# A change to a kernel

A Trainium2 kernel in raw Bass. Each change is traced through the code before it is run; then its result is given, and at the end why.

## The inputs

From the reference program:

~~~python
D_MODEL = 1024
BATCH = 1
SEQ = 256
DEPTH = 1
DEC_BATCH = 8
DEC_SEQ = 16
PAST_LEN = 128
CHUNK = 64
HEAD_DIM = 64
N_HEADS_A = D_MODEL // (2 * HEAD_DIM)
N_HEADS_B = D_MODEL // (2 * HEAD_DIM)
IDX_HEADS = 8
IDX_DIM = 32
TOPK_MAX = 256
QBLK = 128
BAND_PREV = 8
BAND_PAST = BAND_PREV * CHUNK
BAND_W = BAND_PAST + CHUNK
REL_CLIP = 128
PEER_HEADS = 8
PEER_DQ = 256
N_KEYS = 128
N_EXPERTS = N_KEYS * N_KEYS
PEER_TOPK = 16
PEER_BLK = 128
ROPE_THETA = 10000.0
EPS = 1e-6
NEG = -1e30
COL_SIZES = (N_HEADS_A * HEAD_DIM, N_HEADS_A * HEAD_DIM, N_HEADS_A * HEAD_DIM,
             IDX_HEADS * IDX_DIM, IDX_DIM, IDX_HEADS,
             N_HEADS_B * HEAD_DIM, N_HEADS_B * HEAD_DIM, N_HEADS_B * HEAD_DIM,
             2 * D_MODEL)
D_IN = sum(COL_SIZES)
kernel_name = 'chunk_hybrid_dsa_band_peer_step'
_drawn_inputs = setup_inputs
def setup_inputs(seed: int = 0) -> dict:
    key = jax.random.key(seed)
    ks = jax.random.split(key, 24)
    f32 = jnp.float32
    band_rows = min(BAND_PAST, PAST_LEN)
    wa = N_HEADS_A * HEAD_DIM
    wb = N_HEADS_B * HEAD_DIM
    def nrm(k, shape, scale):
        return jax.random.normal(k, shape, f32) * scale
    def gain(k, n):
        return 1.0 + 0.05 * jax.random.normal(k, (DEPTH, n), f32)
    return {
        'x_prompt': nrm(ks[0], (BATCH, SEQ, D_MODEL), 1.0),
        'x_sample': nrm(ks[1], (DEC_BATCH, DEC_SEQ, D_MODEL), 1.0),
        'cache_a_k': nrm(ks[2], (DEPTH, DEC_BATCH, PAST_LEN, N_HEADS_A, HEAD_DIM), 1.0),
        'cache_a_v': nrm(ks[3], (DEPTH, DEC_BATCH, PAST_LEN, N_HEADS_A, HEAD_DIM), 1.0),
        'cache_a_ik': nrm(ks[4], (DEPTH, DEC_BATCH, PAST_LEN, IDX_DIM), 1.0),
        'cache_b_k': nrm(ks[5], (DEPTH, DEC_BATCH, band_rows, N_HEADS_B, HEAD_DIM), 1.0),
        'cache_b_v': nrm(ks[6], (DEPTH, DEC_BATCH, band_rows, N_HEADS_B, HEAD_DIM), 1.0),
        'g_attn': gain(ks[7], D_MODEL),
        'w_in': nrm(ks[8], (DEPTH, D_MODEL, D_IN), D_MODEL ** -0.5),
        'g_qa': gain(ks[9], HEAD_DIM),
        'g_ka': gain(ks[10], HEAD_DIM),
        'g_ik': gain(ks[11], IDX_DIM),
        'g_qb': gain(ks[12], HEAD_DIM),
        'g_kb': gain(ks[13], HEAD_DIM),
        'rel_bias': nrm(ks[14], (DEPTH, N_HEADS_B, 2 * REL_CLIP + 1), 0.1),
        'w_br_a': nrm(ks[15], (DEPTH, wa, D_MODEL), wa ** -0.5),
        'w_br_b': nrm(ks[16], (DEPTH, wb, D_MODEL), wb ** -0.5),
        'w_out': nrm(ks[17], (DEPTH, D_MODEL, D_MODEL), D_MODEL ** -0.5),
        'g_ffn': gain(ks[18], D_MODEL),
        'w_pq': nrm(ks[19], (DEPTH, D_MODEL, PEER_HEADS * PEER_DQ), D_MODEL ** -0.5),
        'peer_c1': nrm(ks[20], (DEPTH, N_KEYS, PEER_DQ // 2), (PEER_DQ // 2) ** -0.5),
        'peer_c2': nrm(ks[21], (DEPTH, N_KEYS, PEER_DQ // 2), (PEER_DQ // 2) ** -0.5),
        'peer_u': nrm(ks[22], (DEPTH, N_EXPERTS, D_MODEL), D_MODEL ** -0.5),
        'peer_v': nrm(ks[23], (DEPTH, N_EXPERTS, D_MODEL), PEER_HEADS ** -0.5),
    }
def setup_inputs(seed=0):
    import zlib
    import numpy as np
    out = dict(_drawn_inputs(seed))
    spreads = {}
    factors = {'g_qa': 3.381, 'g_qb': 4.853, 'rel_bias': 3.209}
    for name, (base, spread) in spreads.items():
        noise = np.random.default_rng([zlib.crc32(name.encode()), seed]).standard_normal(out[name].shape)
        drawn = base * np.exp(spread * noise) if base else spread * noise
        out[name] = __import__('jax').numpy.asarray(drawn.astype(out[name].dtype))
    for name, factor in factors.items():
        out[name] = (out[name] * factor).astype(out[name].dtype)
    return out
~~~

## The kernel

This version passes the check below. Parts that the changes do not touch are left out, as marked.

~~~python
from contextlib import ExitStack
import numpy as np
import concourse.bass as bass
from concourse import mybir
F32 = mybir.dt.float32
U32 = mybir.dt.uint32
ALU = mybir.AluOpType
ACT = mybir.ActivationFunctionType
AX = mybir.AxisListType.X
P = 128
D = 1024
DC = D // P
TILES = 3
SAMPLE = 2
NTOK = TILES * P
STREAMS, NEW, PAST = 8, 16, 128
HEADS, HD = 8, 64
PAIRS = HEADS // 2
IH, ID = 8, 32
CHUNK = 64
REL = 128
PEER_H, PEER_K, NKEYS, DQ = 8, 16, 128, 256
SLOTS = PEER_H * PEER_K
EPS = 1e-6
NEG = -1e30
TAKEN = -3e38
PAD = -2e30
BQ_COL = 1832
GATE_COL = 3368
GROUPS = [("aq", 0, 512), ("ak", 512, 512), ("ix", 1536, 296), ("av", 1024, 512),
          ("bq", BQ_COL, 512), ("bk", BQ_COL + 512, 512), ("bv", BQ_COL + 1024, 512)]
GROUPS += [(f"gate{n}", GATE_COL + 512 * n, 512) for n in range(4)]
NG = len(GROUPS)
SEEN = [128, 256, 256]
SELECT = [64, 64, 36]
ROWS = 6
STEP = 4
STEPS = SLOTS // STEP
U_ROWS = TILES * SLOTS
BLOCKS = 128
VBLOCKS = 4
TOKENS = 4
TGROUPS = P // TOKENS
QH, QG, QS = 2, 4, 32
EXT = 384
class Group:
    def __init__(self, name, tiles, qkv, hT, qk, tmp, merged, merge_tmp, gates, oT, h2T, pqT, scores, trans, accum, iqT,
                 ix, ikrep, loads, w0):
        self.name, self.tiles, self.n, self.w0 = name, tiles, len(tiles), w0
        self.qkv, self.hT, self.qk, self.tmp, self.merged, self.merge_tmp = qkv, hT, qk, tmp, merged, merge_tmp
        self.gates, self.oT, self.pqT, self.scores, self.trans, self.accum = gates, oT, pqT, scores, trans, accum
        self.iqT, self.ix, self.ikrep, self.h2T, self.loads = iqT, ix, ikrep, h2T, loads
PROJ = [5, 6, 8, 9, 10, 12, 13]
GATES = [46, 47, 49, 50]
NORM = [p + 2 for p in PROJ]
AT = dict(heads_a=18, index=19, select=23, score_a=[24, 25, 26, 27], soft_a=28, values_a=[31, 32, 33, 34],
          heads_b=29, score_b=[35, 36, 37, 38], soft_b=39, values_b=[42, 43, 44, 45], branch=51, merge=53,
          out=[54, 55], scale=56, h2=57)
FIRST = -9
QUERY = dict(prompt=[-8, -4, -3, 1, 3], sample=[57, 59, 61, 63])
def query_at(group, n, part, lag=0):
    at = QUERY[group][n]
    return at if at < 0 else at + part + lag
QUERY_STEPS = dict(prompt=[(0, 0, 1), (0, 1, 2), (1, 0, 2), (2, 0, 2), (3, 0, 2)],
                   sample=[(q, 0, 1) for q in range(4)])
ROUTE = [[(-7, -5, -3), (0, 1, 2), (5, 5, 6), (7, 7, 8)], [(m, m, m + 1) for m in (9, 11, 13, 15)],
         [(m, m, m + 1) for m in (61, 63, 65, 67)]]
LAST = dict(out=-7, x1=-6, h2=-4)
DENSE = [(47, 48, 3), (66, 69, 4)]
def dense_at(t, g):
    return DENSE[t][1] + g // DENSE[t][2]
GATES_INDEX = [1, 1]
GATES_HEADS = [2, 2, 1, 1]
def build(nc, i, o):
    with ExitStack() as ctx:
        def sb(name, shape, dt=F32):
            return ctx.enter_context(nc.sbuf_tensor(name, shape, dt))
        def psum(name, shape):
            return ctx.enter_context(nc.psum_tensor(name, shape, F32))
        sems, counts = {}, {}
        def S(name):
            if name not in sems:
                sems[name] = ctx.enter_context(nc.semaphore(name))
                counts[name] = 0
            return sems[name]
        def signal(ins, name):
            ins.then_inc(S(name), 1)
            counts[name] += 1
        def chain(eng, ins, name):
            signal(ins, name)
            eng.wait_ge(sems[name], counts[name])
        ident = sb("ident", [P, P])
        ropet = sb("ropet", [P, 2, TILES, HD // 2])
        ropei = sb("ropei", [P, 2, TILES, ID // 2])
        gain = sb("gain", [P, D])
        hgain = sb("hgain", [P, 4, HD])
        igain = sb("igain", [P, ID])
        own = sb("own", [P, P])
        arena = sb("arena", [P, 33 * D])
        ring0 = sb("ring0", [P, 4096])
        rows_ring = sb("rows_ring", [P, ROWS * D])
        x1 = sb("x1", [P, TILES, D])
        new_bias = sb("new_bias", [P, HEADS, NEW])
        iota = sb("iota", [P, P])
        hot2 = sb("hot2", [P, 2, TOKENS * P])
        cT = sb("cT", [P, 2, P])
        rtop = sb("rtop", [P, QG, 16])
        rtopi = sb("rtopi", [P, QG, 16], U32)
        rtopf = sb("rtopf", [P, QG, 16])
        sv = sb("sv", [P, QH, PEER_K])
        si = sb("si", [P, QH, PEER_K], U32)
        sj = sb("sj", [P, QH, PEER_K], U32)
        sif = sb("sif", [P, 2, QS])
        expert = sb("expert", [P, TILES, SLOTS], U32)
        gate = sb("gate", [P, TILES, SLOTS])
        dots = sb("dots", [P, TILES, SLOTS])
        keys = sb("keys", [P, SAMPLE, 2, SLOTS])
        turned = sb("turned", [P, 3, P])
        ssx = sb("ssx", [P, 2, TILES])
        rsx = sb("rsx", [P, 2, TILES])
        ssh = sb("ssh", [P, 5, 16])
        rsh = sb("rsh", [P, 5, 16])
        mhalf = sb("mhalf", [P, 16])
        mx8 = sb("mx8", [P, 8])
        rowmax = sb("rowmax", [P, HEADS])
        rowsum = sb("rowsum", [P, HEADS])
        rowinv = sb("rowinv", [P, HEADS])
        esum = sb("esum", [P, QH])
        AK, AV, BK, BV, AQ, BQ = range(6)
        where = {"aq": AQ, "bq": BQ, "ak": AK, "av": AV, "bk": BK, "bv": BV}
        dense = [arena[:, n * BLOCKS * P:(n + 1) * BLOCKS * P].rearrange("p (b n) -> p b n", b=BLOCKS) for n in range(2)]
        shared = arena[:, 0:8448]
        bias = arena[:, 8448:10496].rearrange("p (k h c) -> p k h c", k=2, h=HEADS)
        probT = arena[:, 10496:11520].rearrange("p (s c) -> p s c", s=2)
        score = arena[:, 11520:12048].rearrange("p (t c) -> p t c", t=2)
        mask = arena[:, 12048:12560].rearrange("p (t c) -> p t c", t=2)
        ikT = arena[:, 12560:12816]
        iqTs = arena[:, 12816:13328]
        ixs = arena[:, 13328:13920].rearrange("p (t c) -> p t c", t=2)
        hT0 = arena[:, 14336:16384].rearrange("p (c n) -> p c n", c=DC)
        qkv1 = arena[:, 14336:17408]
        out0_weights = arena[:, 17408:21504]
        qk1 = arena[:, 17408:18432]
        merge_tmp1 = arena[:, 18432:19456]
        sc1 = arena[:, 19456:21504].rearrange("p (g k) -> p g k", g=16)
        hT1 = arena[:, 21504:22528].rearrange("p (c n) -> p c n", c=DC)
        prob = arena[:, 22528:24576]
        cand = arena[:, 24576:25088].rearrange("p (h k) -> p h k", h=QH)
        pick = [arena[:, 25088 + 512 * n:25600 + 512 * n].rearrange("p (h k j) -> p h k j", h=QH, k=PEER_K)
                for n in range(2)]
        ring = [ring0[:, :], arena[:, 26112:30208]]
        h2 = arena[:, 30720:33792].rearrange("p (t c) -> p t c", t=TILES)
        hot1 = [arena[:, 30720:31744].rearrange("p (s c) -> p s c", s=2), gain[:, :].rearrange("p (s c) -> p s c", s=2)]
        qkv0 = rows_ring[:, 0:6144]
        sc = [shared[:, 2048 + 2048 * n:4096 + 2048 * n].rearrange("p (g k) -> p g k", g=16) for n in range(2)] + [sc1]
        ext = shared[:, 2048:2048 + HEADS * EXT].rearrange("p (h k) -> p h k", h=HEADS)
        rbias = shared[:, 5120:5120 + HEADS * 257].rearrange("p (h k) -> p h k", h=HEADS)
        raw = shared[:, 0:2048].rearrange("p (s b c) -> p s b c", s=2, b=STREAMS)
        kcT = shared[:, 2048:4096].rearrange("p (s b c) -> p s b c", s=2, b=STREAMS)
        vc = shared[:, 4096:6144].rearrange("p (s b c) -> p s b c", s=2, b=STREAMS)
        cikT = shared[:, 4096:5120].rearrange("p (b c) -> p b c", b=STREAMS)
        QM = 9 * P
        qm = shared[:, 6144:6144 + 2 * QM].rearrange("p (s c) -> p s c", s=2)
        probs2 = h2[:, 1:3, :].rearrange("p t (h k) -> p (t h) k", h=4)
        def probs_of(G, r):
            return probs2 if G.name == "prompt" and r % 2 else probs
        cik = prob[:, 0:256].rearrange("p (b d) -> p b d", b=STREAMS)
        cikrep = prob[:, 256:1280].rearrange("p (b r d) -> p b r d", b=STREAMS, r=4)
        probs = prob[:, :].rearrange("p (h k) -> p h k", h=HEADS)
        rowbuf = rows_ring[:, :].rearrange("p (s c) -> p s c", s=ROWS)
        vblock = ring0[:, :].rearrange("p (s c) -> p s c", s=VBLOCKS)
        wide = psum("wide", [P, 4, 512])
        widef = wide[:, :, :].rearrange("p b c -> p (b c)")
        logits = widef.rearrange("p (h k) -> p h k", h=HEADS)
        trans = [psum("transA", [P, 512]), psum("transB", [P, 512])]
        accum = [psum("accumA", [P, 512]), psum("accumB", [P, 512])]
        built = [trans[0], accum[0]]
        def group(name, tiles, qkv, hT, qk, tmp, merge_tmp, gates, h2T, scores, trans, accum, loads, first_load):
            n = len(tiles)
            return Group(
                name, tiles, qkv=qkv.rearrange("p (a t c) -> p a t c", a=6, t=n),
                hT=hT, qk=qk.rearrange("p (a c n) -> p a c n", a=2, c=PAIRS), tmp=tmp,
                merged=qk.rearrange("p (t c) -> p t c", t=n), merge_tmp=merge_tmp, gates=gates,
                oT=[qkv[:, (4 + k) * n * 512:(5 + k) * n * 512].rearrange("p (c n) -> p c n", c=PAIRS) for k in range(2)],
                h2T=h2T, pqT=prob[:, 0:QG * n * P].rearrange("p (g n) -> p g n", g=QG), scores=scores, trans=trans, accum=accum,
                iqT=iqTs[:, 0:2 * n * P].rearrange("p (c n) -> p c n", c=2), ix=ixs[:, 0:n, :],
                ikrep=prob[:, 1280:1280 + n * P].rearrange("p (t r d) -> p t r d", t=n, r=4), loads=loads,
                w0=first_load)
        LOADS = [name for name, _, _ in GROUPS] + ["br_a", "br_b", "out1", "pq0", "pq1", "pq2", "pq3"]
        G0 = group("prompt", [0, 1], qkv0, hT0,
                   shared[:, 0:2048], shared[:, 0:2048], prob[:, 0:D], [shared[:, 2048:4096], shared[:, 4096:6144]],
                   shared[:, 0:2048].rearrange("p (c n) -> p c n", c=DC), sc, trans, accum, LOADS, 0)
        G1 = group("sample", [SAMPLE], qkv1, hT1, qk1, qk1, merge_tmp1,
                   [prob], hT1, [sc1], trans[1:], accum[1:], LOADS[:-5] + ["out0"] + LOADS[-5:],
                   len(LOADS))
        def query_bank(G, n, k):
            if G is G0 and n == 0:
                return wide[:, 2 + k % 2, :]
            return [accum[1], trans[1]][k % 2]
        bias_rows = nc.dram_tensor("bias_rows", [P, HEADS * EXT], F32).ap()
        def weights_dram(name):
            for group_name, c0, c in GROUPS:
                if name == group_name:
                    return i["w_in"][:, c0:c0 + c].rearrange("(k p) c -> p k c", p=P)
            if name[:2] == "br":
                return i["w_" + name].rearrange("(k p) c -> p k c", p=P)
            c0 = 512 * int(name[-1])
            return i["w_out" if name[:3] == "out" else "w_pq"][:, c0:c0 + 512].rearrange("(k p) c -> p k c", p=P)
        def load_of(G, name):
            return G.w0 + G.loads.index(name)
        def slot_weights(G, name):
            if name not in G.loads:
                return out0_weights.rearrange("p (k c) -> p k c", k=DC)
            n = load_of(G, name)
            chunks, c = weights_dram(name).shape[1:]
            return ring[n % 2][:, 0:chunks * c].rearrange("p (k c) -> p k c", k=chunks)
        def weights_wait(eng, G, name):
            if name not in G.loads:
                eng.wait_ge(S("out0_in"), 16)
                return
            n = load_of(G, name)
            eng.wait_ge(S(f"weights_in{n % 2}"), 16 * (n // 2 + 1))
        def at_index(h):
            return (h % 4) * 2 + h // 4
        def cols(t):
            return slice(t * P, t * P + P)
        def to_all_rows(row):
            return bass.AP(tensor=row.tensor, offset=row.offset, ap=[[0, P], [1, row.shape[-1]]])
        for G in (G0, G1):
            every = range(G.n)
            G.batches = [("h", t, half) for t in every for half in range(2)]
            if G is G1:
                G.batches += [("cik", half) for half in range(2)]
            G.batches += [("index", t) for t in every]
            if G is G0:
                G.batches += [("centroids",)]
# ... lines 237 to 242 left out
            G.batches += [("merged", t, half) for t in every for half in range(2)]
            G.batches += [("h2", t, half) for t in every for half in range(2)]
        for G in (G0, G1):
            bs = [b for b in G.batches if b[0] in "qk" and b[1] == 1]
            rest = [b for b in G.batches if b not in bs]
            k = rest.index(("prob", 0, G.n - 1, 0))
            G.batches = rest[:k] + bs + rest[k:]
        def batch(G, *key):
            return G.batches.index(key)
        def to(G, name):
            return S(f"{G.name}_{name}")
        block = ctx.enter_context(nc.Block())
        def laid(steps):
            k = next(steps)
            m = yield
            while True:
                while k <= m:
                    k = next(steps, 1 << 30)
                m = yield
        def early(steps):
            for k in steps:
                yield FIRST if k >= 0 else k
        def start_laid(between):
            for b in between:
                next(b)
            for m in range(FIRST, 0):
                for b in between:
                    b.send(m)
        def gate_banks():
            banks = [n % 2 for n in range(sum(GATES_INDEX))]
            for r, n in enumerate(GATES_HEADS):
                banks += [(r + n - k) % 2 for k in range(n)]
            return [(7 * G0.n + n, bank) for n, bank in enumerate(banks)]
        def copied_before(bank, units):
            return max(u + 1 for u, b in [(12, 0), (13, 1)] + gate_banks() if u < units and b == bank)
        @block.sync
        def _(sp):
# ... lines 280 to 296 left out
            def load_bias(dst, keys, first, counted):
                for n in range(HEADS):
                    h = n % 4 * 2 + n // 4
                    src = bass.AP(tensor=bias_rows.tensor, offset=bias_rows.offset + h * EXT + first,
                                  ap=[[0, STREAMS], [HEADS * EXT - 1, NEW], [1, keys]])
                    sp.dma_start(dst[:, n, :], src).then_inc(S(counted), 16)
            def load_tables():
                sp.wait_ge(S("ext_stored"), 16)
                sp.wait_ge(to(G0, "transposed"), 2)
                for n in range(2):
                    sp.dma_start(h2[:, 0, n * P:n * P + P], i[f"peer_c{n + 1}"][0]).then_inc(S("centroids_in"), 16)
                for kind, first in enumerate((255, 127)):
                    for odd in range(2):
                        src = bass.AP(tensor=bias_rows.tensor, offset=bias_rows.offset + odd * EXT + first,
                                      ap=[[HEADS * EXT - 1, P], [2 * EXT, 4], [1, P]])
                        sp.dma_start(bias[:, kind, 4 * odd:4 * odd + 4, :], src).then_inc(S("bias_in"), 16)
                load_bias(new_bias[:, :, :], NEW, 255, "new_bias_in")
            def weights(G, name, signalled, value):
                sp.wait_ge(S(signalled), value)
                sp.dma_start(slot_weights(G, name), weights_dram(name)).then_inc(
                    S(f"weights_in{load_of(G, name) % 2}"), 16)
            def cache_load(what, n):
                br, hp = divmod(n, PAIRS)
                src = i[f"cache_{'ab'[br]}_{what}"][0].rearrange("b k h d -> k b (h d)")[:, :, hp * P:hp * P + P]
                if n >= 2:
                    b2, hp2 = divmod(n - 2, PAIRS)
                    if what == "k":
                        sp.wait_ge(to(G1, "transposed"), batch(G1, "cache", b2, hp2, 1) + 1)
                    else:
                        sp.wait_ge(to(G1, "pv_done"), b2 * PAIRS + hp2 + 1)
                dst = raw if what == "k" else vc
                sp.dma_start(dst[:, n % 2], src).then_inc(S(f"{what}cache_in{n % 2}"), 16)
# ... lines 329 to 377 left out
        def _(pool):
# ... lines 379 to 393 left out
            def inverse_rms(src, dst, n, width, signalled):
                chain(pool, pool.tensor_scalar(src, src, 1.0 / width, EPS, ALU.mult, ALU.add), "pool_step")
                signal(pool.tensor_tensor(dst, src, mhalf[:, 0:n], ALU.pow), signalled)
# ... lines 397 to 399 left out
            def steps(G):
                def store(src, name, width):
                    dst = o[f"{name}_{G.name}"]
                    if G is G1:
                        dst = dst[0].rearrange("b t h d -> (b t) (h d)" if width > ID else "b t d -> (b t) d")
                        pool.dma_start(dst, src[:, 0, 0:width]).then_inc(S("state_stored"), 16)
                        return
                    dst = dst[0, 0].rearrange("t h d -> t (h d)") if width > ID else dst[0, 0]
                    pool.dma_start(dst.rearrange("(t p) c -> p t c", p=P), src[:, :, 0:width]).then_inc(
                        S("state_stored"), 16)
                head = ready = 0
                for g, (name, _, _) in enumerate(GROUPS[:7]):
                    yield NORM[g] + 1
                    if name == "ix" or name in ("aq", "ak", "bq", "bk"):
                        m, n, w = (4, G.n, ID) if name == "ix" else (("aq", "ak", "bq", "bk").index(name), 8 * G.n, HD)
                        head += 1
                        pool.wait_ge(to(G, "heads_squared"), head)
# ... lines 417 to 426 left out
                    else:
                        pool.wait_ge(to(G, "group_copied"), G.n * (g + 1))
                        store(G.qkv[:, where[name]], f"{name[0]}_v", 512)
                yield AT["scale"] + 1
                for t in G.tiles:
                    pool.wait_ge(S("squares_summed"), TILES + t + 1)
# ... lines 433 to 438 left out
            def gather(n):
                t, k = divmod(n % U_ROWS if n < U_ROWS else n - SLOTS, SLOTS)
                if n >= ROWS:
                    pool.wait_ge(S("row_used"), n - ROWS + 1)
                index = bass.IndirectOffsetOnAxis(ap=expert[:, t, k:k + 1], axis=0)
                pool.indirect_dma_start(rowbuf[:, n % ROWS, :], None, u_rows if n < U_ROWS else v_rows, index).then_inc(
                    S(f"rows{n % ROWS}"), 16)
            between = [laid(steps(G1))]
# ... lines 447 to 456 left out
        def _(act):
            def squares(t, n):
                chain(act, act.activation(prob[:, D:2 * D], x1[:, t, :], ACT.Square, accum_out=ssx[:, n, t:t + 1]),
                      "squares_summed")
# ... lines 461 to 463 left out
            def copy_out(G, key, pieces, *waits):
                n = batch(G, *key)
                act.wait_ge(to(G, "transposed"), n + 1)
                for name, value in waits:
                    act.wait_ge(S(name), value)
                for m, (dst, c0, c1) in enumerate(pieces):
                    src = G.trans[n % len(G.trans)][:, c0:c1]
                    if len(dst.shape) == 3:
                        src = src.rearrange("p (c n) -> p c n", c=dst.shape[1])
                    ins = act.activation(dst, src, ACT.Copy)
                    if m == len(pieces) - 1:
                        ins.then_inc(to(G, "transposes_copied"), 1)
            def copy_rows(G, name, t, half):
                dst = G.h2T if name == "h2" else G.hT
                copy_out(G, (name, t, half), [(dst[:, 4 * half:4 * half + 4, cols(t)], 0, 512)])
            for t in range(SAMPLE):
# ... lines 480 to 483 left out
            def steps(G):
                every = range(G.n)
                def groups(gs, lay):
                    for g, at in zip(gs, lay):
                        yield at
                        for t in every:
                            u = g * G.n + t
                            unit(u, G.accum[u % len(G.accum)])
                def unit(u, bank):
                    g, t = divmod(u, G.n)
                    name, _, c = GROUPS[g]
                    act.wait_ge(to(G, "group_done"), u + 1)
                    src = bank[:, 0:c]
                    if name.startswith("gate"):
                        if G is G0:
                            act.wait_ge(S("ext_stored"), 16)
                        m = g - 7
                        act.activation(G.gates[t][:, m * 512:m * 512 + 512], src, ACT.Sigmoid).then_inc(
                            to(G, "group_copied"), 1)
                    else:
                        dst = G.ix[:, t, :] if name == "ix" else G.qkv[:, where[name], t, :]
                        act.activation(dst, src, ACT.Copy).then_inc(to(G, "group_copied"), 1)
                def heads_out(br):
                    for m, name in enumerate("qk"):
                        for t in every:
                            copy_out(G, (name, br, t), [(G.qk[:, m, :, cols(t)], 0, 512)])
                units = iter(gate_banks())
                def gate_units(n):
                    for _ in range(n):
                        u, bank = next(units)
                        unit(u, accum[bank])
                yield from groups(range(7), [p + 1 for p in PROJ])
                yield AT["heads_a"]
                if G is G1:
                    for half in range(2):
                        copy_out(G, ("cik", half), [(cikT[:, 4 * half:4 * half + 4, :], 0, 512)])
                for t in every:
                    copy_out(G, ("index", t), [(G.iqT[:, :, cols(t)], 0, 256), (ikT[:, cols(t)], 256, 384)])
                if G is G0:
                    copy_out(G, ("centroids",), [(cT[:, :, :], 0, 256)])
                    for half in range(2):
                        copy_rows(G1, "h", 0, half)
                heads_out(0)
                yield AT["index"] + 4
                for t in every:
                    seen = SEEN[G.tiles[t]]
                    act.wait_ge(to(G, "index_done"), t + 1)
                    if t:
                        act.wait_ge(to(G, "scored"), t)
                    act.activation(probs[:, :, 0:seen], logits[:, :, 0:seen], ACT.Relu).then_inc(to(G, "relu_done"), 1)
                    if G is G0:
                        gate_units(GATES_INDEX[t])
                for br in range(2):
                    ab = "ab"[br]
                    for t in every:
                        r = br * G.n + t
                        pr = probs_of(G, r)
                        seen = SEEN[G.tiles[t]]
                        nk = seen // P
                        if G is G1:
                            for hp in range(PAIRS):
                                yield AT["score_" + ab][hp]
                                n = br * PAIRS + hp
                                for half in range(2):
                                    waits = [(f"{G.name}_pair_scored", n - 1)] if n >= 2 else []
                                    copy_out(G, ("cache", br, hp, half),
                                             [(kcT[:, n % 2, 4 * half:4 * half + 4, :], 0, 512)], *waits)
                        if r == 0 and G is G0:
                            gate_units(1)
                        yield AT["soft_" + ab] + 1
                        act.wait_ge(to(G, "rowmax_ready"), r + 1)
                        for h in range(HEADS):
                            act.activation(pr[:, h, 0:seen], pr[:, h, 0:seen], ACT.Exp, bias=rowmax[:, h:h + 1],
                                           accum_out=rowsum[:, h:h + 1]).then_inc(to(G, "exp_done"), 1)
                        if G is G0:
                            gate_units(GATES_HEADS[r] - (r == 0))
                        elif not br:
                            heads_out(1)
                        for hp in range(PAIRS):
                            yield AT["values_" + ab][hp]
                            m = r * PAIRS + hp
                            waits = [(f"{G.name}_pv_done", m - 1)] if m >= 2 else []
                            copy_out(G, ("prob", br, t, hp), [(probT[:, hp % 2, 0:2 * nk * P], 0, 2 * nk * P)], *waits)
                        act.wait_ge(to(G, "pv_done"), (r + 1) * PAIRS)
                        act.activation(G.oT[br][:, :, cols(t)],
                                       G.accum[r % len(G.accum)][:, :].rearrange("p (c n) -> p c n", c=PAIRS),
                                       ACT.Copy).then_inc(to(G, "attended"), 1)
                        if r == 0 and G is G0:
                            heads_out(1)
                if G is G1:
                    yield from groups(range(7, NG), [p + 1 for p in GATES])
                yield AT["merge"]
                for t in every:
                    for half in range(2):
                        copy_rows(G, "merged", t, half)
                for t in every:
                    yield LAST["out"] if t else AT["scale"]
                    act.wait_ge(to(G, "x1_added"), 2 * t + 2)
                    squares(G.tiles[t], 1)
                    yield LAST["out"] if t else AT["h2"]
                    for half in range(2):
                        copy_rows(G, "h2", t, half)
            def queries(G):
                r = 0
                for n, (q, t0, t1) in enumerate(QUERY_STEPS[G.name]):
                    for k in range(QG):
                        if k % 2 == 0:
                            yield query_at(G.name, n, k // 2, 1)
                        act.wait_ge(to(G, "query_done"), QG * n + k + 1)
                        if n:
                            act.wait_ge(to(G, "score_done"), r)
                        act.activation(G.pqT[:, k, t0 * P:t1 * P], query_bank(G, n, k)[:, 0:(t1 - t0) * P],
                                       ACT.Copy).then_inc(to(G, "query_copied"), 1)
                    yield query_at(G.name, n, 2, 1)
                    for t in range(t0, t1):
                        act.wait_ge(to(G, "score_done"), r + 1)
                        act.activation(G.scores[t][:, QG * q:QG * q + QG, :],
                                       wide[:, r % 4, :].rearrange("p (g k) -> p g k", g=QG), ACT.Copy).then_inc(
                            to(G, "router_copied"), 1)
                        r += 1
            def softmax_exps(t):
                for q in range(4):
                    yield ROUTE[t][q][1]
                    act.wait_ge(S("picked"), 4 * t + q + 1)
                    act.activation(sv[:, :, :], sv[:, :, :], ACT.Exp).then_inc(S("expert_exp"), 1)
            def gelus(t):
                parts = 4 if t == SAMPLE else 1
                w = SLOTS // parts
                for q in range(parts):
                    yield t * STEPS + STEPS // parts * (q + 1)
                    act.wait_ge(S("row_used"), t * SLOTS + w * (q + 1))
                    part = dots[:, t, q * w:q * w + w]
                    act.activation(part, part, ACT.Gelu).then_inc(S("gelu_done"), 1)
            def dense_weights(t):
                yield DENSE[t][0]
                act.wait_ge(S("turned"), t + 1)
                if t:
                    act.wait_ge(S("built"), TGROUPS * t)
                bank = built[0][:, 0:3 * P].rearrange("p (a n) -> p a n", a=3)
                act.activation(turned[:, 1, :], bank[:, 1, :], ACT.Copy, scale=-1.0).then_inc(S("turned_copied"), 1)
                act.activation(turned[:, 0::2, :], bank[:, 0::2, :], ACT.Copy).then_inc(S("turned_copied"), 1)
                def put(g):
                    n = t * TGROUPS + g
                    act.wait_ge(S("built"), n + 1)
                    act.activation(dense[t][:, :, g * TOKENS:g * TOKENS + TOKENS],
                                   built[(g + 1) % 2][:, :].rearrange("p (n b) -> p b n", n=TOKENS),
                                   ACT.Copy).then_inc(S("dense_put"), 1)
                for g in range(TGROUPS):
                    yield dense_at(t, g)
                    n = t * TGROUPS + g
                    if g == 0:
                        act.wait_ge(S("turned_copied"), 2 * t + 2)
                        act.wait_ge(S("iota_set"), 1)
                    if n >= 2:
                        act.wait_ge(S("built"), n - 1)
                    for j in range(TOKENS):
                        tok = g * TOKENS + j
                        act.activation(hot2[:, n % 2, j * P:j * P + P], iota[:, :], ACT.Abs,
                                       bias=turned[:, 1, tok:tok + 1]).then_inc(S("apart"), 1)
                    act.wait_ge(S("apart"), TOKENS * (n + 1))
                    act.activation(hot2[:, n % 2, :], hot2[:, n % 2, :], ACT.Relu, bias=1.0, scale=-1.0).then_inc(
                        S("hot2_ready"), 1)
                    if g == 0 and t == 0:
                        act.wait_ge(S("routed"), 8)
                        act.wait_ge(to(G0, "query_done"), 20)
                        act.wait_ge(to(G1, "pair_scored"), 8)
                        act.wait_ge(to(G1, "logits_read"), 2)
                        act.wait_ge(to(G1, "pv_done"), 8)
                        act.wait_ge(S("state_stored"), 16 * 10)
                    elif g == 0:
                        act.wait_ge(S("routed"), 12)
                        act.wait_ge(S("row_used"), SAMPLE * SLOTS)
                        act.wait_ge(to(G1, "score_done"), 4)
                    if g:
                        put(g - 1)
                put(TGROUPS - 1)
            between = [laid(x) for x in (early(steps(G0)), queries(G0), softmax_exps(0), softmax_exps(1), steps(G1),
                                         queries(G1), softmax_exps(SAMPLE), gelus(0), dense_weights(0), gelus(1),
                                         dense_weights(1), gelus(SAMPLE))]
            start_laid(between)
            for m in range((TILES + 1) * STEPS):
                for b in between:
                    b.send(m)
        @block.tensor
        def _(pe):
            pe.wait_ge(S("ident_set"), 1)
            def transposes(G, key, sources):
                n, banks = batch(G, *key), len(G.trans)
                if n >= banks:
                    pe.wait_ge(to(G, "transposes_copied"), n - banks + 1)
                elif G is G1:
                    pe.wait_ge(to(G0, "transposes_copied"), batch(G0, "centroids") + 1)
                for m, src in enumerate(sources):
                    ins = pe.transpose(G.trans[n % banks][:, m * P:m * P + P], src, ident[:, :])
                ins.then_inc(to(G, "transposed"), 1)
            def rows(G, name, src, t, half):
                transposes(G, (name, t, half), [src[:, c * P:c * P + P] for c in range(4 * half, 4 * half + 4)])
            def h_rows(G):
                for t in range(G.n):
                    pe.wait_ge(to(G, "h_ready"), t + 1)
                    for half in range(2):
                        rows(G, "h", h2[:, G.tiles[t], :], t, half)
            h_rows(G0)
            def steps(G):
                every = range(G.n)
                banks = len(G.accum)
                def unit(u, bank):
                    g, t = divmod(u, G.n)
                    name, _, c1 = GROUPS[g]
                    weights_wait(pe, G, name)
                    for c in range(DC):
                        ins = pe.matmul(bank[:, 0:c1], G.hT[:, c, cols(t)], slot_weights(G, name)[:, c, :],
                                        start=c == 0, stop=c == DC - 1)
                    ins.then_inc(to(G, "group_done"), 1)
                def projection(gs, lay):
                    for g, at in zip(gs, lay):
                        yield at
                        for t in every:
                            u = g * G.n + t
                            if G is G1 and g == 7:
                                pe.wait_ge(to(G, "attended"), 2)
                            elif G is G1 and u == 0:
                                pe.wait_ge(to(G0, "query_copied"), 20)
                            elif u >= banks:
                                pe.wait_ge(to(G, "group_copied"), u - banks + 1)
                            unit(u, G.accum[u % banks])
                units = iter(gate_banks())
                def gate_units(n, r=0):
                    for _ in range(n):
                        u, bank = next(units)
                        pe.wait_ge(to(G, "group_copied"), copied_before(bank, u))
                        if r > 1 or (r and bank != r % 2):
                            pe.wait_ge(to(G, "attended"), r if bank != r % 2 else r - 1)
                        unit(u, accum[bank])
                if G is G1:
                    yield PROJ[0]
                pe.wait_ge(to(G, "transposes_copied"), 2 * G.n)
                yield from projection(range(7), PROJ)
                yield AT["heads_a"]
                pe.wait_ge(to(G, "index_ready"), 1)
                pe.wait_ge(to(G, "heads_ready"), 4)
# ... lines 725 to 728 left out
                for t in every:
                    transposes(G, ("index", t), [G.ix[:, t, 0:P], G.ix[:, t, P:2 * P],
                                                 G.ikrep[:, t].rearrange("p r d -> p (r d)")])
                if G is G0:
                    pe.wait_ge(S("centroids_in"), 32)
                    transposes(G, ("centroids",), [h2[:, 0, n * P:n * P + P] for n in range(2)])
                    h_rows(G1)
                    pe.wait_ge(to(G1, "transposes_copied"), 2)
                def heads_in(br):
                    for name, w in (("q", BQ if br else AQ), ("k", BK if br else AK)):
                        for t in every:
                            transposes(G, (name, br, t), [G.qkv[:, w, t, hp * P:hp * P + P] for hp in range(PAIRS)])
                heads_in(0)
                yield AT["index"]
                pe.wait_ge(to(G, "transposes_copied"), batch(G, "index", G.n - 1) + 1)
                if G is G1:
                    pe.wait_ge(to(G0, "router_copied"), 8)
                    pe.wait_ge(S("iqm_ready"), 1)
                for t in every:
# ... lines 748 to 750 left out
                    for h in range(IH):
                        if h and h % 2 == 0:
                            yield AT["index"] + h // 2
                        r0 = ID * (h % 4)
                        part = slice(r0, r0 + ID)
# ... lines 756 to 805 left out
                def probs_in(br, t, hp):
                    pr = probs_of(G, br * G.n + t)
                    transposes(G, ("prob", br, t, hp), [pr[:, odd * 4 + hp, k * P:k * P + P] for odd in range(2)
                                                        for k in range(SEEN[G.tiles[t]] // P)])
# ... lines 810 to 856 left out
                else:
                    for br in range(2):
                        yield AT["score_" + "ab"[br]][0]
                        yield from score_heads(br, 0)
                        if not br:
                            yield AT["heads_b"]
                            heads_in(1)
                        yield AT["values_" + "ab"[br]][0]
                        yield from weigh_values(br, 0)
                if G is G1:
                    yield from projection(range(7, NG), GATES)
                yield AT["branch"]
                pe.wait_ge(to(G, "attended"), 2 * G.n)
                pe.wait_ge(to(G, "logits_read"), 2 * G.n)
                for br in range(2):
                    name = "br_" + "ab"[br]
                    weights_wait(pe, G, name)
                    for t in every:
# ... lines 875 to 882 left out
                        ins.then_inc(to(G, "branches_done"), 1)
                yield AT["merge"]
                for t in every:
                    pe.wait_ge(to(G, "merged_ready"), t + 1)
                    for half in range(2):
                        rows(G, "merged", G.merged[:, t, :], t, half)
                for t in every:
# ... lines 890 to 905 left out
                    if G is G1:
                        yield AT["h2"]
                    if t == G.n - 1:
                        h2_rows(G, t)
            def h2_rows(G, t):
                pe.wait_ge(S("h2_ready"), G.tiles[t] + 1)
                for half in range(2):
                    rows(G, "h2", h2[:, G.tiles[t], :], t, half)
            def queries(G):
                r = 0
                for n, (q, t0, t1) in enumerate(QUERY_STEPS[G.name]):
                    yield query_at(G.name, n, 0)
                    weights_wait(pe, G, f"pq{q}")
                    pe.wait_ge(to(G, "transposes_copied"), batch(G, "h2", t1 - 1, 1) + 1)
                    pe.wait_ge(to(G, "branches_read"), 2 * G.n)
                    if t1 == G.n:
# ... lines 922 to 942 left out
            def dense_weights(t):
                yield DENSE[t][0]
                pe.wait_ge(S("routed"), 4 * t + 4)
                pe.wait_ge(S("weights_ready"), t + 1)
# ... lines 947 to 984 left out
        def _(v):
            def step(ins, name="dve_step"):
                chain(v, ins, name)
            v.wait_ge(S("gain_in"), 16)
            for t in range(TILES):
                G = G1 if t == SAMPLE else G0
                v.wait_ge(S("row_scale"), t + 1)
                signal(v.scalar_tensor_tensor(out=h2[:, t, :], in0=x1[:, t, :], scalar=rsx[:, 0, t:t + 1],
                                              in1=gain[:, :], op0=ALU.mult, op1=ALU.mult), f"{G.name}_h_ready")
            v.wait_ge(S("rbias_in"), 16)
# ... lines 995 to 998 left out
            def rope(x, cos, sin, half, tmp, ready):
                lo, hi = x[..., 0:half], x[..., half:2 * half]
                signal(v.tensor_tensor(tmp[0], lo, cos, ALU.mult), "dve_step")
                signal(v.tensor_tensor(tmp[1], hi, sin, ALU.mult), "dve_step")
                signal(v.tensor_tensor(tmp[2], hi, cos, ALU.mult), "dve_step")
                step(v.tensor_tensor(tmp[3], lo, sin, ALU.mult))
                step(v.tensor_tensor(lo, tmp[0], tmp[1], ALU.subtract))
                step(v.tensor_tensor(hi, tmp[2], tmp[3], ALU.add), ready)
            def streams_apart(dst, src):
                return v.tensor_copy(dst.rearrange("p (b c) -> p b c", c=P + NEW)[:, :, 0:NEW],
                                     src.rearrange("p (b j) -> p b j", j=NEW))
            def steps(G):
# ... lines 1011 to 1014 left out
                for g, (what, _, _) in enumerate(GROUPS[:7]):
                    yield NORM[g]
                    if what in ("aq", "ak", "bq", "bk"):
                        k, n = ("aq", "ak", "bq", "bk").index(what), 8 * G.n
                        v.wait_ge(to(G, "group_copied"), G.n * (g + 1))
                        x = G.qkv[:, where[what]].rearrange("p t (h d) -> p (t h) d", d=HD)
# ... lines 1021 to 1038 left out
                    if what == "ix":
# ... lines 1040 to 1058 left out
                        rope(ik, ropei[:, 0, tiles], ropei[:, 1, tiles], ID // 2, tmp, name + "_ik_ready")
                yield AT["heads_a"] - 1
                if G is G1:
                    v.wait_ge(S("new_bias_in"), 16 * HEADS)
# ... lines 1063 to 1069 left out
                step(v.tensor_copy(G.ikrep, G.ix[:, :, 256:288].unsqueeze(2).to_broadcast([P, G.n, 4, ID])),
                     name + "_index_ready")
                yield AT["index"]
                if G is G1:
                    v.wait_ge(to(G, "transposes_copied"), batch(G, "index", 0) + 1)
                    for c in range(2):
                        signal(streams_apart(qm[:, c, :], G.iqT[:, c, :]), "iqm_ready" if c else "dve_step")
                yield AT["select"]
                v.wait_ge(S("own_set"), 1)
                for t in every:
# ... lines 1080 to 1091 left out
                    if G is G1:
                        for hp in range(2):
                            v.wait_ge(to(G, "index_done"), 1)
                            signal(streams_apart(qm[:, hp, :], G.qk[:, 0, hp, :]), "qm_ready")
                        yield AT["select"] + 1
                    if tile < SAMPLE:
                        step(v.memset(score[0:CHUNK, t, n - CHUNK:n], NEG))
# ... lines 1099 to 1101 left out
                    for _ in range(SELECT[tile] // 8):
                        step(v.max(mx8[:, :], s))
                        step(v.match_replace(s, mx8[:, :], s, TAKEN))
                    if SELECT[tile] % 8:
                        step(v.max(mx8[:, :], s))
                        step(v.memset(mx8[:, SELECT[tile] % 8:8], PAD))
                        step(v.match_replace(score[:, t, :], mx8[:, :], score[:, t, :], TAKEN))
                    step(v.tensor_scalar(mask[:, t, 0:n], s, TAKEN / 2, NEG, ALU.is_gt, ALU.mult), "mask_ready")
                for br in range(2):
                    ab = "ab"[br]
                    for t in every:
# ... lines 1113 to 1134 left out
                        else:
# ... lines 1136 to 1141 left out
                            for k, kind in enumerate(kinds):
                                step(v.scalar_tensor_tensor(out=place[:, :, k * P:k * P + P],
                                                            in0=logits[:, :, k * P:k * P + P], scalar=HD ** -0.5,
                                                            in1=bias[:, kind], op0=ALU.mult, op1=ALU.add),
                                     name + "_logits_read" if k == len(kinds) - 1 else "dve_step")
                        step(v.tensor_reduce(rowmax[:, :], pr, AX, ALU.max))
                        step(v.tensor_scalar(rowmax[:, :], rowmax[:, :], -1.0, None, ALU.mult), name + "_rowmax_ready")
                        yield AT["soft_" + ab] + 2
                        v.wait_ge(to(G, "exp_done"), HEADS * (r + 1))
                        step(v.reciprocal(rowinv[:, :], rowsum[:, :]))
                        step(v.tensor_tensor(pr, pr, rowinv[:, :].unsqueeze(2).to_broadcast([P, HEADS, n]), ALU.mult),
                             name + "_probs_ready")
                yield AT["branch"] + 1
                for t in every:
                    v.wait_ge(to(G, "branches_done"), t + 1)
# ... lines 1157 to 1167 left out
                for t in every:
                    for n in range(2):
# ... lines 1170 to 1173 left out
                        step(v.tensor_tensor(part, G.accum[u % len(G.accum)][:, :], part, ALU.add), name + "_x1_added")
                    yield LAST["h2"] if t else AT["scale"] + 1
                    tile = G.tiles[t]
                    v.wait_ge(S("row_scale"), TILES + tile + 1)
                    signal(v.scalar_tensor_tensor(out=h2[:, tile, :], in0=x1[:, tile, :], scalar=rsx[:, 1, tile:tile + 1],
                                                  in1=gain[:, :], op0=ALU.mult, op1=ALU.mult), "h2_ready")
            def together(instructions, name="dve_step"):
                for ins in instructions:
                    signal(ins, name)
                v.wait_ge(sems[name], counts[name])
            def top16(values, top, index, rows):
                together(v.max(top(n)[:, 0:8], values(n)) for n in rows)
                together(v.max_index(index(n)[:, 0:8], top(n)[:, 0:8], values(n)) for n in rows)
                together(v.match_replace(values(n), top(n)[:, 0:8], values(n), TAKEN) for n in rows)
                together(v.max(top(n)[:, 8:16], values(n)) for n in rows)
                together(v.max_index(index(n)[:, 8:16], top(n)[:, 8:16], values(n)) for n in rows)
            def route(t):
                G, scores = (G1 if t == SAMPLE else G0), sc[t]
                v.wait_ge(S("iota_set"), 1)
                full = [P, QH, PEER_K, PEER_K]
                for q in range(4):
                    at = ROUTE[t][q]
                    yield at[0]
                    v.wait_ge(to(G, "router_copied"), q + 1 if t == SAMPLE else 2 * q + t + 1)
# ... lines 1198 to 1233 left out
            def weights(t):
                parts = 4 if t == SAMPLE else 1
                w = SLOTS // parts
                for q in range(parts):
                    yield t * STEPS + STEPS // parts * (q + 1) + 1
                    v.wait_ge(S("gelu_done"), t + q + 1)
                    part = dots[:, t, q * w:q * w + w]
                    step(v.tensor_tensor(part, part, gate[:, t, q * w:q * w + w], ALU.mult), "weights_ready")
# ... lines 1242 to 1257 left out
            for m in range((TILES + 1) * STEPS):
                for n in range(m * STEP, m * STEP + STEP):
                    v.wait_ge(S(f"rows{n % ROWS}"), 16 * (n // ROWS + 1))
                    row = rowbuf[:, n % ROWS, :]
                    if n < U_ROWS:
                        t, k = divmod(n, SLOTS)
                        v.tensor_tensor_reduce(row, row, h2[:, t, :], 1.0, 0.0, ALU.mult, ALU.add,
                                               dots[:, t, k:k + 1]).then_inc(S("row_used"), 1)
                        continue
# ... lines 1267 to 1277 left out
NAMES = ["x_prompt", "x_sample", "cache_a_k", "cache_a_v", "cache_a_ik", "cache_b_k", "cache_b_v", "g_attn", "w_in",
         "g_qa", "g_ka", "g_ik", "g_qb", "g_kb", "rel_bias", "w_br_a", "w_br_b", "w_out", "g_ffn", "w_pq",
         "peer_c1", "peer_c2", "peer_u", "peer_v"]
MATRICES = ("w_in", "w_br_a", "w_br_b", "w_out", "w_pq")
OUTS = [("y_prompt", (1, 256, D)), ("y_sample", (STREAMS, NEW, D)),
# ... lines 1283 to 1288 left out
def rope_table(half):
    inverse = np.power(np.float32(10000.0), -np.arange(half, dtype=np.float32) / np.float32(half))
    row = np.arange(P)
    positions = np.stack([row, row + P, PAST + row % NEW], axis=1).astype(np.float32)
    angle = (positions[:, :, None] * inverse[None, None, :].astype(np.float32)).astype(np.float32)
    return np.ascontiguousarray(np.stack([np.cos(angle), np.sin(angle)], axis=1).astype(np.float32))
def kernel(**inputs):
# ... lines 1296 to 1302 left out
    for name, a in given.items():
        arrays[f"in_{name}"] = a
        ap = nc.dram_tensor(f"in_{name}", a.shape, mybir.dt.from_np(a.dtype), kind="ExternalInput").ap()
        ins[name] = ap[0] if name in MATRICES else ap
    for name, shape in OUTS:
        outs[name] = nc.dram_tensor(f"out_{name}", shape, F32, kind="ExternalOutput").ap()
# ... lines 1309 to 1312 left out
~~~

## The check

Each version is built for the chip and then run in the instruction-level simulator with its race detector on. The run must end, and the outputs must be finite and agree with the reference within bounds. A version can fail by a data race, a semaphore race, a deadlock, NaN or inf, wrong values, a read of memory that it has not written, or a refusal by the build. The simulator fills memory that was never written with NaN and refuses most reads of bytes that still belong to an earlier tile.

## Change 1, to the kernel above

~~~diff
--- before.py
+++ after.py
@@ -50,23 +50,23 @@
         self.qkv, self.hT, self.qk, self.tmp, self.merged, self.merge_tmp = qkv, hT, qk, tmp, merged, merge_tmp
         self.gates, self.oT, self.pqT, self.scores, self.trans, self.accum = gates, oT, pqT, scores, trans, accum
         self.iqT, self.ix, self.ikrep, self.h2T, self.loads = iqT, ix, ikrep, h2T, loads
-PROJ = [5, 6, 8, 9, 10, 12, 13]
-GATES = [46, 47, 49, 50]
+PROJ = [2, 3, 4, 5, 6, 7, 8]
+GATES = [39, 40, 41, 42]
 NORM = [p + 2 for p in PROJ]
-AT = dict(heads_a=18, index=19, select=23, score_a=[24, 25, 26, 27], soft_a=28, values_a=[31, 32, 33, 34],
-          heads_b=29, score_b=[35, 36, 37, 38], soft_b=39, values_b=[42, 43, 44, 45], branch=51, merge=53,
-          out=[54, 55], scale=56, h2=57)
+AT = dict(heads_a=12, index=13, select=17, score_a=[18, 19, 20, 21], soft_a=22, values_a=[24, 25, 26, 27],
+          heads_b=23, score_b=[28, 29, 30, 31], soft_b=32, values_b=[35, 36, 37, 38], branch=43, merge=45,
+          out=[46, 47], scale=48, h2=49)
 FIRST = -9
-QUERY = dict(prompt=[-8, -4, -3, 1, 3], sample=[57, 59, 61, 63])
+QUERY = dict(prompt=[-8, -4, -3, 1, 3], sample=[49, 51, 53, 55])
 def query_at(group, n, part, lag=0):
     at = QUERY[group][n]
     return at if at < 0 else at + part + lag
 QUERY_STEPS = dict(prompt=[(0, 0, 1), (0, 1, 2), (1, 0, 2), (2, 0, 2), (3, 0, 2)],
                    sample=[(q, 0, 1) for q in range(4)])
 ROUTE = [[(-7, -5, -3), (0, 1, 2), (5, 5, 6), (7, 7, 8)], [(m, m, m + 1) for m in (9, 11, 13, 15)],
-         [(m, m, m + 1) for m in (61, 63, 65, 67)]]
+         [(m, m, m + 1) for m in (53, 55, 57, 59)]]
 LAST = dict(out=-7, x1=-6, h2=-4)
-DENSE = [(47, 48, 3), (66, 69, 4)]
+DENSE = [(40, 41, 2), (66, 66, 4)]
 def dense_at(t, g):
     return DENSE[t][1] + g // DENSE[t][2]
 GATES_INDEX = [1, 1]
~~~

### Trace

1. The diff, hunk by hunk:
   - PROJ moves from [5,6,8,9,10,12,13] to [2,3,4,5,6,7,8]. These are the sample group's projections into accum[1], with semaphores sample_group_done and sample_group_copied and the weight ring. NORM follows as [4..10].
   - GATES moves from [46,47,49,50] to [39..42] (accum[1], prob).
   - AT moves about six to eight slots earlier: heads, index, select, scores, values, branch, merge, out, scale, h2.
   - QUERY sample moves to [49,51,53,55]. QUERY prompt stays [-8,-4,-3,1,3].
   - ROUTE for tile 2 moves to 53, 55, 57, 59.
   - DENSE becomes [(40,41,2),(66,66,4)], touching turned, hot1, hot2, built and both dense areas.

   No wait count, buffer or shape changes. Only the slot at which each instruction enters its engine's queue moves.

2. How a slot becomes program order. `laid` runs a generator while `k <= m` and stops when the yielded slot exceeds m. `start_laid` first sends -9 to -1, then the loop sends m = 0, 1, 2 and so on. One engine's stream is therefore the concatenation of slots. A wait placed at slot m stands ahead of every instruction of that engine at slot m+1. Each engine has its own instruction stream (the Trainium skill's "Trainium Architecture — The Big Picture"), so a wait that is not met stops what follows it there.

3. Late part first: DENSE tile 0. The first group is at 41 and the last at 41 + 31//2 = 56. ACT at g == 0 waits for prompt_query_done 20, sample_pair_scored 8, sample_logits_read 2, sample_pv_done 8, state_stored 160 and routed 8. Does any producer now stand after slot 41?
   - The sample's score_b slots end at 31.
   - soft_b is 32 and values_b end at 38, whose ACT copies are also at 38.
   - Routing of tile 1 ends at 16.
   - The last projection is at 8 and its store at 13.

   All stand before 41. `dense[0]` covers arena 0 to 16383, including AK, AV, BK and BV of qkv1 at 14336 to 16383. The values read by pv and the stores are covered by pv_done and state_stored. The sample oT begins at 14336 + 2048 = 16384, outside. These waits still close the reuse.

4. DENSE tile 1 at 66.
   - ACT copies turned at 66 after `turned` >= 2. PE needs routed 8 and weights_ready 2.
   - `weights(1)` yields 32 + 32 + 1 = 65, and gelus(1) yields 64.
   - At g == 0, ACT waits for routed 12 (tile 2 ends at 60), row_used 256 (rows through slot 63) and sample_score_done 4 (PE queries from 49 to about 57).

   Every producer but that of `turned` stands at or before 65. The DVE and PE bodies of dense_weights are partly left out, so nothing more is claimed of their inner order.

5. Does gain survive? hot1[1] is the gain buffer and hot1 has two entries of two 512-wide halves, which suggests an index by tile. The sample's h2 reads gain at AT["scale"] + 1 = 49, and tile 1's dense work starts at 66. The gap is larger than before on that reading; the indexing lines are left out.

6. Sample routing against gathers. The sample's U rows start at slot 64 with n = 256. Tile 2 routing now ends at 60, where it formerly ended at 68 and supplied slots by quarters. This move only makes expert indices available earlier.

7. Early part: PROJ[0] = 2 against the prompt queries, which stay. For the sample group, PE steps run:
   - `yield PROJ[0]`, giving 2;
   - `pe.wait_ge(to(G, "transposes_copied"), 2 * G.n)`, which is 2, met by the h copies done in the early prompt steps;
   - `projection(range(7), PROJ)`, yielding 2 again, which is still k <= m;
   - u = 0, g = 0, so the branch `elif G is G1 and u == 0: pe.wait_ge(to(G0, "query_copied"), 20)` is taken.

   So at slot 2 PE waits for prompt_query_copied >= 20.

8. Can 20 be reached by then? QUERY_STEPS["prompt"] has five entries and each copies QG = 4 banks, so 20 needs all five.
   - Entries n = 0, 1, 2 are at -8, -4, -3: count 12.
   - Entry n = 3 is at `query_at` = 1 on PE, with its second half at 2 if PE splits as ACT does: count at most 16.
   - Entry n = 4 is (3, 0, 2). PE's printed line `yield query_at(G.name, n, 0)` gives 3 + 0 + 0 = 3.

   Its matmuls, which raise query_done to 17 through 20, enter the PE stream at slot 3 or later. ACT's copies are preceded by `act.wait_ge(to(G, "query_done"), QG * n + k + 1)`, so copy 17 needs query_done 17.

9. Could something else supply the missing four? The only printed increment of query_copied is the ACT activation in `queries`, one per k. ACT at slot 4 waits for query_done 17. PE at slot 2 waits for query_copied 20 and never reaches slot 3. PE's reorder covers only LDWEIGHTS pulled ahead, while matmuls keep program order (the Trainium skill's "TensorE: Matmul & The Clock Gate"), and the blocked wait is ahead of the n = 4 matmuls. With the old value 5, entry n = 4 lay at 3 and 4, ahead of the wait, and 20 was reachable. Does the order of generators within slot 2 matter? No: entry n = 4 is at slot 3 under either order. The cycle is closed.

10. The PE list of generators is left out. ACT's shows `queries(G0)` passed to `laid` unwrapped, and PE's generator yields through the same `query_at`, so the slot rule applies to it as printed.

11. Weighing. Steps 3 to 6 show no fault in the later slots. Steps 7 to 9 give a cycle independent of timing: PE waits for ACT's copies 17 to 20, and ACT waits for PE matmuls queued behind that wait. It is met near the start, before any output of the sample group. The forecast is a deadlock.

Verdict before the run: it deadlocks (chance of passing: 3 in 100).

### Result

The version deadlocked.

~~~text
DeadlockException: Deadlock detected!
simulate(): machine quiescent with 12 timeline(s) still parked — deadlock:
  Core 0: ACT waits for PE, PE waits for ACT.
  Core 0: ACT is stuck at I-2890 (Activation, kernel.py:505): sample_group_done (Sem121) is 0 and must be >= 1. PE I-4538 (Matmult, kernel.py:695) would add 1, but comes 8 instructions after I-4530, where PE is stuck; 10 more instructions would add to it.
  Core 0: PE is stuck at I-4530 (EventSemaphore, just before kernel.py:695): prompt_query_copied (Sem178) is 16 and must be >= 20. ACT I-2897 (Activation, kernel.py:595) would add 1, but comes 4 instructions after I-2890, where ACT is stuck; 3 more instructions would add to it.
  Core 0: DVE is stuck at I-7111 (TensorTensor, kernel.py:1022): sample_group_copied (Sem167) is 0 and must be >= 1. ACT I-2890 (Act
~~~

## Why change 1 failed

Another version passed the same check. Against the failing version:

~~~diff
--- before.py
+++ after.py
@@ -53,17 +53,17 @@
 PROJ = [2, 3, 4, 5, 6, 7, 8]
 GATES = [39, 40, 41, 42]
 NORM = [p + 2 for p in PROJ]
-AT = dict(heads_a=12, index=13, select=17, score_a=[18, 19, 20, 21], soft_a=22, values_a=[24, 25, 26, 27],
+AT = dict(heads_a=13, index=14, select=17, score_a=[18, 19, 20, 21], soft_a=22, values_a=[24, 25, 26, 27],
           heads_b=23, score_b=[28, 29, 30, 31], soft_b=32, values_b=[35, 36, 37, 38], branch=43, merge=45,
           out=[46, 47], scale=48, h2=49)
 FIRST = -9
-QUERY = dict(prompt=[-8, -4, -3, 1, 3], sample=[49, 51, 53, 55])
+QUERY = dict(prompt=[-8, -4, -3, -2, -1], sample=[49, 51, 53, 55])
 def query_at(group, n, part, lag=0):
     at = QUERY[group][n]
     return at if at < 0 else at + part + lag
 QUERY_STEPS = dict(prompt=[(0, 0, 1), (0, 1, 2), (1, 0, 2), (2, 0, 2), (3, 0, 2)],
                    sample=[(q, 0, 1) for q in range(4)])
-ROUTE = [[(-7, -5, -3), (0, 1, 2), (5, 5, 6), (7, 7, 8)], [(m, m, m + 1) for m in (9, 11, 13, 15)],
+ROUTE = [[(-7, -5, -3), (0, 1, 2), (3, 3, 4), (4, 4, 5)], [(m, m, m + 1) for m in (6, 8, 9, 10)],
          [(m, m, m + 1) for m in (53, 55, 57, 59)]]
 LAST = dict(out=-7, x1=-6, h2=-4)
 DENSE = [(40, 41, 2), (66, 66, 4)]
@@ -603,7 +603,7 @@
                         r += 1
             def softmax_exps(t):
                 for q in range(4):
-                    yield ROUTE[t][q][1]
+                    yield max(ROUTE[t][q][1], -4)
                     act.wait_ge(S("picked"), 4 * t + q + 1)
                     act.activation(sv[:, :, :], sv[:, :, :], ACT.Exp).then_inc(S("expert_exp"), 1)
             def gelus(t):
~~~

PE and ACT each wait for a signal the other has queued behind its own wait. `PROJ[0]` moved to slot 2, so PE stands there at `pe.wait_ge(to(G0, "query_copied"), 20)`. Prompt query entries 0 to 3 give 4 × 4 = 16 copies, the value the message prints. Entry 4 starts on PE at `query_at` = 3, behind that wait, and its copies lie on ACT at slots 4 and 5.

ACT parks earlier. At slot 3 (`PROJ` + 1) the sample's first `unit` waits for sample_group_done 1. PE's I-4538, 8 instructions behind I-4530, would give it. The 17th copy, I-2897, is 4 instructions behind I-2890. DVE waits downstream for sample_group_copied.

The rule comes from the code and the message: `laid` fixes each engine's program order, and a wait holds all that follows it. The failing kernel's base put `PROJ[0]` at 5 on PE and 6 on ACT, after entry 4 (3 and 4 on PE, 4 and 5 on ACT).

`QUERY` prompt ending in -2, -1 cures this: every entry then precedes slot 0 on both engines. The rest of that hunk and the `max(..., -4)` do not feed this cycle. A chip would hang too, since the skill's architecture page gives each engine its own stream, synchronised only by semaphores (not run).

The trace in hindsight. The forecast was right, and steps 7 to 9 decided it: the wait for 20 at slot 2, with entry 4 first issued by PE at slot 3. The count of 16 matches the message.

Step 9, "ACT at slot 4 waits for query_done 17", is false for this run: ACT never reaches slot 4. It is parked at slot 3 on sample_group_done 1, as I-2890 shows. Step 11's "ACT waits for PE matmuls queued behind that wait" holds as worded, but the matmul awaited is the sample's first projection, I-4538, and not one of entry 4's as step 9 has it. The cycle that step 9 names would also block, once ACT came that far.

Step 5 rested on a guessed index of hot1, and step 10 on PE's left-out list of generators.

To carry over: when a slot table moves one group's phase earlier, check for each engine that no increment needed by a wait in that phase depends on anything queued behind that wait, including increments another engine makes after a wait of its own.
